# A change to a kernel

A Trainium2 kernel in Tile. Each change is traced through the code before it is run; then its result is given, and at the end why.

## The inputs

From the reference program:

~~~python
D_MODEL = 1024
BATCH = 1
SEQ = 512
DEPTH = 1
DA_HEADS = 4
DA_HEAD_DIM = 64
DA_V_DIM = 2 * DA_HEAD_DIM
DA_QK_WIDTH = DA_HEADS * 2 * DA_HEAD_DIM
DA_WIDTH = DA_HEADS * DA_V_DIM
Q_BLOCK = 128
HB_HEADS = 4
HB_HEAD_DIM = 64
HB_WIDTH = HB_HEADS * HB_HEAD_DIM
MAX_NEG_LOGIT = 80.0
GC_HEADS = 4
GC_KEY_DIM = 32
GC_VAL_DIM = 64
GC_KEY_WIDTH = GC_HEADS * GC_KEY_DIM
GC_WIDTH = GC_HEADS * GC_VAL_DIM
GC_GATE_RANK = 16
GC_GATE_NORMALIZER = 16.0
CHUNK = 64
N_BRANCH = 3
D_FF = 4 * D_MODEL
N_MOD = 6
EPS = 1e-6
IN_SIZES = (DA_QK_WIDTH, DA_QK_WIDTH, DA_WIDTH,
            HB_WIDTH, HB_WIDTH, HB_WIDTH, HB_WIDTH, HB_WIDTH,
            GC_KEY_WIDTH, GC_KEY_WIDTH, GC_WIDTH, GC_WIDTH,
            GC_GATE_RANK, GC_GATE_RANK,
            N_BRANCH * D_MODEL)
D_IN = (2 * DA_QK_WIDTH + DA_WIDTH + 5 * HB_WIDTH + 2 * GC_KEY_WIDTH + 2 * GC_WIDTH
        + 2 * GC_GATE_RANK + N_BRANCH * D_MODEL)
DEPTH_2 = 2
N_MIXERS = 2
N_ATTN_LAYERS = (DEPTH_2 + 1) // 2
def setup_inputs(seed=0):
    out = dict(first_inputs(seed))
    for name, value in second_inputs(seed + 1).items():
        if name != "x":
            out[name + "_2"] = value
    return out
def setup_inputs(seed=0):
    import zlib
    import numpy as np
    out = dict(_drawn_inputs(seed))
    spreads = {}
    factors = {'diff_lambda': 2.667,
     'diff_subln_g': 3.711,
     'hgrn_norm_g': 6.04,
     'gla_gate_b': 8.0,
     'gla_norm_g': 7.155,
     'sgu_ln_g_2': 3.682,
     'sgu_ln_b_2': 21.902,
     'ffn_conv_b_2': 3.491,
     'sgu_b_s_2': 4.88}
    for name, (base, spread) in spreads.items():
        noise = np.random.default_rng([zlib.crc32(name.encode()), seed]).standard_normal(out[name].shape)
        drawn = base * np.exp(spread * noise) if base else spread * noise
        out[name] = __import__('jax').numpy.asarray(drawn.astype(out[name].dtype))
    for name, factor in factors.items():
        out[name] = (out[name] * factor).astype(out[name].dtype)
    return out
~~~

## The kernel

This version passes the check below. Parts that the changes do not touch are left out, as marked.

~~~python
import math
from collections import deque
from contextlib import ExitStack
import concourse.bass as bass
import concourse.tile as tile
from concourse import mybir
from concourse._compat import with_exitstack
F32 = mybir.dt.float32
F32R = mybir.dt.float32r
I32 = mybir.dt.int32
AF = mybir.ActivationFunctionType
ALU = mybir.AluOpType
AX = mybir.AxisListType
PSUM = bass.MemoryType.PSUM
P = 128
S = 512
H = S // 2
D = 1024
KD = D // P
NT = S // P
EPS = 1e-6
STEP = 650
class Block:
    def __init__(self, kt, n):
        self.kt, self.n, self.parts = kt, n, []
    def at(self, k, c0, n):
        off = k * self.n + c0
        sl = slice(off % S, off % S + n)
        return tuple(x[:, sl] for x in self.parts[off // S])
# ... lines 30 to 33 left out
class Weights:
    PERIOD = 1300
    def __init__(self, core):
        self.c = core
        self.items, self.names = [], {}
        self.raw = {}
# ... lines 40 to 43 left out
        self.live = set()
        self.limit = 2
# ... lines 46 to 55 left out
            t = self.c.raw_p.tile([P, 2048], F32, tag="raw", name="raw")[:, 0:kt * n]
# ... lines 57 to 60 left out
    def begin(self):
# ... lines 62 to 68 left out
        raw, (_, kt, n) = self.raw.pop(i), self.items[i]
        w = self.ready[i] = Block(kt, n)
        end = kt * n
        for a in range(0, end, S):
            self.pieces.append((w, raw[:, a:min(a + S, end)], a + S >= end))
    def tick(self):
        if not self.pieces and len(self.live) < self.limit:
# ... lines 76 to 93 left out
                self.begin()
            self.tick()
        return self.ready[i]
    def done(self, key):
        i = self.names[key]
        self.live.discard(i)
        del self.ready[i]
class Core:
    def __init__(self, ctx, tc, n_slab):
        self.tc, self.nc = tc, tc.nc
        pool = lambda name, bufs, **kw: ctx.enter_context(tc.tile_pool(name=name, bufs=bufs, **kw))
        self.const = pool("const", 1)
        self.raw_p = pool("raw", 2)
        self.slab_p = pool("slab", n_slab)
        self.pad_p = pool("pad", 2)
        self.small_p = pool("small", 8)
# ... lines 110 to 117 stand in the diff
        self.fillers = deque()
        self.late = deque()
# ... lines 120 to 130 stand in the diff
        return (self.small_p if n <= 16 else self.stat_p).tile([P, n], dt, tag=f"sm{n}", name=name)
    def mm(self, name="mm"):
        return self.mm_p.tile([P, S], F32, tag="mm", name=name)
    def mx(self, name="mx"):
        return self.mx_p.tile([P, S], F32, tag="mx", name=name)
    def fill(self, ns):
        while ns > 0 and self.fillers:
            try:
                ns -= next(self.fillers[0])
            except StopIteration:
                self.fillers.popleft()
    def weave(self, chain):
        for ns in chain:
            self.fill(ns)
    def drain(self):
        while self.fillers:
            self.fill(1e9)
    def run(self, gen):
        for _ in gen:
# ... lines 150 to 166 left out
    def tiles(self, tiles, outer=False):
        groups = [tiles] if outer else [[t] for t in tiles]
        for g in groups:
# ... lines 170 to 172 left out
            for k in range(g[0][0]):
                for (nk, f, n, _), p in zip(g, ps):
# ... lines 175 to 177 left out
                    self.W.spend(STEP * n // S)
                    yield STEP * n // S
            for (_, _, n, evac), p in zip(g, ps):
                self.held += 1
                self.later(2 * S // n, lambda p=p, n=n, evac=evac: self.evacuate(evac, p[:, 0:n]))
# ... lines 183 to 186 left out
        mm = self.nc.tensor.matmul
        mm(out, lhsT=l[0], rhs=r[0], start=first, stop=False)
        mm(out, lhsT=l[0], rhs=r[1], start=False, stop=False)
        mm(out, lhsT=l[1], rhs=r[0], start=False, stop=last)
    def fm_tile(self, w, m, x, evac, a=0, b=S):
        return (len(x), lambda k: (w.col(k, m), (x[k][0][:, a:b], x[k][1][:, a:b])), b - a,
                lambda ps: evac(m, ps, slice(a, b)))
    def tok_tile(self, w, t, x, evac):
        ts = slice(t * P, t * P + P)
        return (len(x), lambda k: ((x[k][0][:, ts], x[k][1][:, ts]), w.row(k)), w.n,
                lambda ps: evac(t, ps))
    def fm(self, key, x, evac, a=0, b=S):
        w = self.W.get(key)
        yield from self.tiles([self.fm_tile(w, m, x, evac, a, b) for m in range(w.n // P)])
        self.W.done(key)
    def tok(self, key, x, evac):
        w = self.W.get(key)
        yield from self.tiles([self.tok_tile(w, t, x, evac) for t in range(NT)])
        self.W.done(key)
    def setup(self):
        nc = self.nc
        self.ident = self.const.tile([P, P], F32, name="ident")
# ... lines 209 to 212 left out
        nc.gpsimd.affine_select(out=self.ident, in_=self.ones, pattern=[[-1, P]], base=0, channel_multiplier=1,
# ... lines 214 to 222 left out
    def rows(self, name, loaded):
        t, n = loaded
        ps = self.mx("rows_ps")
        self.nc.tensor.transpose(ps[:, 0:n], t[0:n, 0:P], self.ident[0:n, 0:n])
# ... lines 227 to 229 left out
    def split(self, src, hi, lo):
        self.nc.scalar.copy(hi, src)
# ... lines 232 to 240 left out
    def diag(self, r, n):
        dg = self.slab("dg")
        self.nc.vector.tensor_tensor(
            out=dg[:, 0:n * P].rearrange("p (t c) -> p t c", c=P),
            in0=self.ident.unsqueeze(1).to_broadcast([P, n, P]),
# ... lines 246 to 248 left out
        n = dg.shape[1]
        ps = self.mx("spread")
        self.nc.tensor.matmul(ps[:, 0:n], lhsT=self.ones, rhs=dg, start=True, stop=True)
        return ps[:, 0:n]
    def token_sums(self, acc, a, b):
        ps = self.mx("sums")
        n = (b - a) // P
        for i in range(n):
            self.nc.tensor.matmul(ps[:, i:i + 1], lhsT=acc[:, a + i * P:a + (i + 1) * P], rhs=self.ones[:, 0:1],
                                  start=True, stop=True)
        return ps[:, 0:n]
    def add_square(self, acc, x, ts, first, wait=2):
        nc = self.nc
        if first:
            nc.scalar.activation(out=acc[:, ts], in_=x[:, ts], func=AF.Square)
# ... lines 264 to 270 stand in the diff
        if r_out is not None:
            self.nc.gpsimd.tensor_copy(r_out[:, a // P:(a + H) // P], r)
        return self.diag(r, H // P)
    def skewed(self, n, stages, ns):
        for i in range(n + max(d for d, _ in stages)):
            for d, f in stages:
                if 0 <= i - d < n:
                    f(i - d)
            yield ns
    def plan_out(self, name, w, j0, n):
        if n == 4:
            for cc in range(2):
                self.W.block((name, j0, cc), w, j0, 4, 512 * cc, 512)
        else:
            for cc in range(4):
                self.W.block((name, j0, cc), w, j0, n, 256 * cc, 256)
    def out_part(self, name, j0, hs, put):
        for cc in range(2 if len(hs) == 4 else 4):
            w = self.W.get((name, j0, cc))
            n = w.n // P
            f = lambda m, ps, ts, cc=cc, n=n: put(cc * n + m, ps, ts)
            yield from self.tiles([self.fm_tile(w, m, hs, f) for m in range(n)])
            self.W.done((name, j0, cc))
    def out_half(self, name, j0, hs, put, a):
        w = [self.W.get((name, j0, cc)) for cc in range(2)]
        for cc in range(2):
            f = lambda m, ps, ts, cc=cc: put(cc * 4 + m, ps, ts)
            yield from self.tiles([self.fm_tile(w[cc], m, hs, f, a, a + H) for m in range(4)])
            if a:
# ... lines 300 to 306 stand in the diff
        self.weave(chain(0))
        self.drain()
        self.fillers.append(first(0))
        self.weave(chain(H))
# ... lines 311 to 317 stand in the diff
    def fetch(self):
        x = []
        for k in range(KD):
            x.append(self.slab(f"x{k}"))
            self.nc.gpsimd.dma_start(out=x[k], in_=self.x_dram[k])
        return x
    def scaled_split(self, x, gain, out, ts):
        nc = self.nc
        hi, lo = out[0][:, ts], out[1][:, ts]
        nc.scalar.activation(out=hi, in_=x[:, ts], func=AF.Copy, scale=gain)
        nc.vector.scalar_tensor_tensor(out=lo, in0=x[:, ts], scalar=gain, in1=hi.bitcast(F32), op0=ALU.mult,
                                       op1=ALU.subtract)
class Scan:
    def __init__(self, core, name, dk, escale, gap):
        self.c, self.name, self.dk, self.escale, self.gap = core, name, dk, escale, gap
    def cumulate(self, la_f, la_b, n):
        c, nc = self.c, self.c.nc
        out = {}
        for w, mask in ((64, c.m64), (256, c.m256)):
# ... lines 337 to 339 left out
            ends = c.small(f"ends{w}", S // w)
# ... lines 341 to 344 left out
    def factors(self, t, b):
# ... lines 346 to 349 left out
        G = S // (2 * b)
# ... lines 351 to 355 left out
        add = lambda o, x, y: nc.vector.tensor_tensor(out=o, in0=x, in1=y, op=ALU.add)
# ... lines 357 to 391 left out
    def head(self, h):
        per = P // self.dk
        return h // per, slice((h % per) * self.dk, (h % per + 1) * self.dk)
    def near(self, tiles):
# ... lines 396 to 398 left out
        vh = lambda x: x.rearrange("p (h j t) -> p h j t", j=NT, t=32)
        near = self.near_w = c.slab("near")
        levels = (1, 2, 4, 8, 16)
        qk = [(t["q"], t["ksum"]) for t in tiles]
        for n, b in enumerate((0,) + levels):
            nxt = [self.factors(t, levels[n]) for t in tiles] if n < len(levels) else None
            yield self.gap
            for r in range(per):
                heads = range(r, 4, per)
                ps = c.mx("near_ps")
                for u, h in enumerate(heads):
                    i, pr = self.head(h)
                    q, k = qk[i]
                    for j in range(NT):
                        for g in range(4):
                            ts = slice(j * P + 32 * g, j * P + 32 * g + 32)
                            nc.tensor.matmul(ps[32 * g:32 * g + 32, u * P + j * 32:u * P + j * 32 + 32],
                                             lhsT=k[pr, ts], rhs=q[pr, ts], start=True, stop=True)
                if b == 0:
                    nc.scalar.copy(vh(near)[:, r::per], vh(ps[:, 0:len(heads) * P]))
                else:
                    for u, h in enumerate(heads):
                        nc.vector.copy_predicated(out=vj(near[:, h * P:(h + 1) * P]),
                                                  mask=c.lmask[b].unsqueeze(1).to_broadcast([P, NT, 32]),
                                                  data=vj(ps[:, u * P:(u + 1) * P]))
            qk = nxt
    def far(self, tiles, v):
        c, nc = self.c, self.c.nc
        near = self.near_w
        per = 4 // len(tiles)
        banks = None
        fac = [None] * len(tiles)
        def product(h, pt):
# ... lines 432 to 438 stand in the diff
            for b in (256, 128, 64, 32):
                fac[i][b] = self.factors(tiles[i], b)
                yield self.gap
        yield from prepare(0)
        last = None
        for h in range(4):
# ... lines 445 to 451 stand in the diff
                mm = lambda o, b, ss, ts: nc.tensor.matmul(o, lhsT=fac[i][b][1][pr, ss], rhs=fac[i][b][0][pr, ts],
                                                           start=True, stop=True)
                half = slice(256, 512) if j < 2 else slice(0, 256)
                mm(ps[:, half], 256, js, half)
                oj = slice((j ^ 1) * P, (j ^ 1) * P + P)
                mm(ps[:, oj], 128, js, oj)
                for a in range(2):
                    s0, t0 = j * P + 64 * a, j * P + 64 * (1 - a)
                    o = ps[64 * a:64 * a + 64]
# ... lines 461 to 476 stand in the diff
        yield 1500
        product(*last)
A_Q, A_K, A_V, B_Q, B_FF, B_FB, B_I, B_G = 0, 512, 1024, 1536, 1792, 2048, 2304, 2560
C_Q, C_K, C_V, C_G, C_LR, GATES = 2816, 2944, 3072, 3328, 3584, 3616
class Block1:
    def __init__(self, core, I):
        self.c, self.I = core, I
    def plan(self):
        W, I = self.c.W, self.I
        w = I["w_in"][0]
        for kb in range(4):
            W.block(("first", kb), w, 2 * kb, 2, B_Q, 768)
        for key, c0, n in (("lr", C_LR, 32), ("cqk", C_Q, 256), ("b_i", B_I, 256), ("c_v", C_V, 256), ("b_g", B_G, 256),
                           ("c_g", C_G, 256), ("a_v0", A_V, 256), ("a_v1", A_V + 256, 256), ("a_k0", A_K, 256),
                           ("a_q0", A_Q, 256), ("a_k1", A_K + 256, 256), ("a_q1", A_Q + 256, 256)):
            W.block(key, w, 0, KD, c0, n)
        for br in (1, 2, 0):
            for cc in range(4):
                W.block(("gate", br, cc), w, 0, KD, GATES + br * D + 256 * cc, 256)
# ... lines 496 to 500 left out
        for part in range(2):
            self.c.plan_out("w_out", I["w_out"][0], 4 * part, 4)
# ... lines 503 to 512 left out
        c, nc, I = self.c, self.c.nc, self.I
# ... lines 514 to 531 left out
        c, nc, I = self.c, self.c.nc, self.I
# ... lines 533 to 556 left out
    def masks(self):
        c, nc = self.c, self.c.nc
        for n, w in (("m64", 64), ("m256", 256)):
            m = c.const.tile([P, S], F32, name=n)
# ... lines 561 to 566 left out
        ts = nc.vector.tensor_scalar
        ts(out=xp[:, 0:32], in0=xp[:, 0:32], scalar1=31, scalar2=None, op0=ALU.bitwise_and)
# ... lines 569 to 577 left out
    def ada_loads(self, cb):
        c, nc, I = self.c, self.c.nc, self.I
        out = {}
        for sec in (1, 0):
            c0 = sec * D + cb * S
            for k in range(KD):
                t = c.slab("ada")
                nc.sync.dma_start(out=t, in_=I["ada_w"][0, k * P:(k + 1) * P, c0:c0 + S])
                out[sec, k] = t
        return out
    def ada_early(self, cb, w):
        c, nc = self.c, self.c.nc
        for sec in (1, 0):
# ... lines 591 to 595 left out
            sl = slice(sec * 8 + 4 * cb, sec * 8 + 4 * cb + 4)
            nc.vector.tensor_tensor(out=self.mod[:, sl], in0=ps[:, 0:4], in1=self.ada_b[:, sl], op=ALU.add)
        k4 = slice(4 * cb, 4 * cb + 4)
        nc.vector.scalar_tensor_tensor(out=self.gain1[:, k4], in0=self.mod[:, 8 + 4 * cb:12 + 4 * cb], scalar=1.0,
                                       in1=self.g_mix[:, k4], op0=ALU.add, op1=ALU.mult)
    def ada_late(self, sec):
        c, nc, I = self.c, self.c.nc, self.I
        acc = []
        for cb in range(2):
            c0 = sec * D + cb * S
            a = None
            for k in range(KD):
                t = c.slab("ada")
                nc.gpsimd.dma_start(out=t, in_=I["ada_w"][0, k * P:(k + 1) * P, c0:c0 + S])
                yield 2600
                if a is None:
                    a = c.slab("ada_acc")
                    nc.vector.tensor_scalar(out=a, in0=t, scalar1=self.cond[:, k:k + 1], scalar2=None, op0=ALU.mult)
                else:
                    nc.vector.scalar_tensor_tensor(out=a, in0=t, scalar=self.cond[:, k:k + 1], in1=a, op0=ALU.mult,
                                                   op1=ALU.add)
            acc.append(a)
        yield 600
        ps = c.mx("ada")
        for m in range(8):
            nc.tensor.matmul(ps[:, m:m + 1], lhsT=acc[m // 4][:, m % 4 * P:m % 4 * P + P], rhs=c.ones[:, 0:1],
                             start=True, stop=True)
        sl = slice(sec * 8, sec * 8 + 8)
        nc.vector.tensor_tensor(out=self.mod[:, sl], in0=ps[:, 0:8], in1=self.ada_b[:, sl], op=ALU.add)
# ... lines 625 to 634 stand in the diff
        ada.append(self.ada_loads(1))
        c.setup()
        self.constants()
        ss = [c.small("ss_x", 4) for _ in range(2)]
# ... lines 639 to 645 stand in the diff
        dg = c.diag(r, NT)
        x = []
# ... lines 648 to 654 stand in the diff
        nc.vector.tensor_copy(sp, c.spread(dg))
        self.masks()
        c.store(x)
        banks = [(c.mm if i < 3 else c.mx)(f"first{i}") for i in range(6)]
        self.h = []
        for kb in range(4):
            if kb % 2 == 0:
                self.ada_early(kb // 2, ada[kb // 2])
            w = c.W.get(("first", kb))
            for k in (2 * kb, 2 * kb + 1):
                t = c.slab("hn")
                nc.vector.tensor_tensor(out=t, in0=x[k], in1=sp, op=ALU.mult)
                nc.scalar.activation(out=t, in_=t, func=AF.Identity, scale=self.gain1[:, k:k + 1], bias=self.mod[:, k:k + 1])
                hl = c.pair("h")
                c.split(t, *hl)
# ... lines 670 to 684 left out
        for i in range(4):
            z = c.slab("z")
            if i % 2:
                nc.scalar.copy(z, banks[2 + i])
# ... lines 689 to 701 left out
    def hgrn_inputs(self):
        c, nc = self.c, self.c.nc
        sc = self.scan_b = Scan(c, "b", 64, 1.0, 2600)
        for i in range(2):
# ... lines 706 to 728 left out
            Cf, Xb, _ = t["cum"][64]
# ... lines 730 to 751 left out
    def proj_lr(self):
        c, nc = self.c, self.c.nc
        w = c.W.get("lr")
        ps = c.mm("lr")
# ... lines 756 to 760 left out
        nc.scalar.copy(self.lr[0:32], ps[0:32])
# ... lines 762 to 773 left out
    def proj_values(self, key, name):
        c, nc = self.c, self.c.nc
        v = [c.slab(name + "0"), c.slab(name + "1")]
        setattr(self, name, [v[j // 2][:, j % 2 * 256:j % 2 * 256 + 256] for j in range(NT)])
        yield from c.tok(key, self.h, lambda t, ps: nc.scalar.copy(v[t // 2][:, t % 2 * 256:t % 2 * 256 + 256], ps))
# ... lines 779 to 782 left out
    def proj_a(self):
        c, nc = self.c, self.c.nc
        self.aq, self.ak, self.av = [], [], [c.slab(f"av{t}") for t in range(NT)]
        def put(lst, scale, name):
            def f(m, ps, ts):
                s = c.slab(name)
                nc.scalar.activation(out=s, in_=ps, func=AF.Copy, scale=scale(len(lst)))
                lst.append(s)
            return f
        for i in range(2):
            yield from c.tok(f"a_v{i}", self.h,
                             lambda t, ps, i=i: nc.scalar.copy(self.av[t][:, 256 * i:256 * i + 256], ps))
        for i in range(2):
            yield from c.fm(f"a_k{i}", self.h, put(self.ak, lambda h: 1.0, "ak"))
            yield from c.fm(f"a_q{i}", self.h, put(self.aq, lambda h: 0.125 * 4.0 ** (h + 1), "aq"))
    def scan_out(self, scan, g2, name):
        c, nc = self.c, self.c.nc
        on = []
        for i in range(2):
            bank = scan.banks[i]
            sq, ss = c.slab("sq"), c.small("ss_o", 8)
            nc.scalar.activation(out=sq, in_=bank, func=AF.Square)
            nc.vector.tensor_reduce(out=ss, in_=sq.rearrange("p (h d) -> p h d", d=64), axis=AX.X, op=ALU.add)
# ... lines 806 to 813 left out
        for m in range(2):
            ps = c.mx("oT")
            for t in range(NT):
                nc.tensor.transpose(ps[:, t * P:(t + 1) * P], on[t // 2][:, t % 2 * 256 + m * P:t % 2 * 256 + m * P + P],
                                    c.ident)
# ... lines 819 to 825 left out
        c, nc, I = self.c, self.c.nc, self.I
# ... lines 827 to 836 left out
        ps = c.mx("lam")
# ... lines 838 to 848 left out
    def diff_attention(self):
        c, nc = self.c, self.c.nc
        units = [(qt, h) for qt in range(NT) for h in range(4)]
        p, wt, on, o_ps = {}, {}, [], {}
        def scores(u):
# ... lines 854 to 856 left out
            for i in range(2):
                pr = slice(64 * i, 64 * i + 64)
# ... lines 859 to 867 left out
        def weights(u, den):
# ... lines 869 to 873 left out
        def transposes(u):
            tp = c.mx("wT")
            for j in range(NT):
                nc.tensor.transpose(tp[:, j * P:(j + 1) * P], p[u][0][:, j * P:(j + 1) * P], c.ident)
            wt[u] = c.slab("wT")
            nc.scalar.copy(wt[u], tp)
            del p[u]
        def product(u):
# ... lines 882 to 885 left out
            for j in range(NT):
                nc.tensor.matmul(o_ps[qt][:, h * P:(h + 1) * P], lhsT=w[:, j * P:(j + 1) * P],
                                 rhs=self.av[j][:, h * P:(h + 1) * P], start=j == 0, stop=j == NT - 1)
            if h == 3:
                o = o_ps.pop(qt)
                sq, ss = c.slab("sq"), c.small("ss_a", 4)
                nc.scalar.activation(out=sq, in_=o, func=AF.Square)
                nc.vector.tensor_reduce(out=ss, in_=sq.rearrange("p (h d) -> p h d", d=P), axis=AX.X, op=ALU.add)
# ... lines 894 to 900 left out
        for u in range(N + 3):
# ... lines 902 to 904 left out
            if 1 <= u <= N:
                weights(u - 1, dens.pop(u - 1))
# ... lines 907 to 914 left out
        for h in range(4):
            ps = c.mx("oaT")
            for t in range(NT):
                nc.tensor.transpose(ps[:, t * P:(t + 1) * P], on[t][:, h * P:(h + 1) * P], c.ident)
            o = c.slab("oga")
            nc.scalar.activation(out=o, in_=ps, func=AF.Copy, scale=self.sub8)
            hl = c.pair("oa")
            c.split(o, *hl)
            out.append(hl)
            yield 500
    DIFF_GAP = 2000
    def gate(self, br, cc, th):
        c, nc = self.c, self.c.nc
        def tanh(m, ps, ts):
            t = th[br, 2 * cc + m] = c.slab("gate")
            nc.scalar.activation(out=t, in_=ps, func=AF.Tanh, scale=0.5)
        yield from c.fm(("gate", br, cc), self.h, tanh)
    def merge(self, br, name, th):
        c, nc = self.c, self.c.nc
        for cc in range(4):
            yield from self.gate(br, cc, th)
# ... lines 936 to 942 stand in the diff
                    a = self.merged[2 * cc + m]
                    nc.vector.scalar_tensor_tensor(out=g, in0=g, scalar=1.0, in1=ps, op0=ALU.add, op1=ALU.mult)
                    nc.vector.tensor_tensor(out=a, in0=a, in1=g, op=ALU.add)
            yield from c.fm(("up", br, cc), self.out[name], up)
    def gates_a(self, th):
        for cc in range(4):
            yield from self.gate(0, cc, th)
    def up_a(self, th):
        c, nc = self.c, self.c.nc
        self.ms = [c.pair("m") for _ in range(KD)]
        keys = [("up", 0, 0), ("up", 0, 1)]
        w = [c.W.get(k) for k in keys]
        for a, b in ((0, H), (H, S)):
            def up(cc):
                def f(m, ps, ts):
                    m += 4 * cc
                    g, acc = th[0, m], self.merged[m]
                    nc.vector.scalar_tensor_tensor(out=g[:, ts], in0=g[:, ts], scalar=1.0, in1=ps, op0=ALU.add, op1=ALU.mult)
                    nc.vector.tensor_tensor(out=acc[:, ts], in0=acc[:, ts], in1=g[:, ts], op=ALU.add)
                    c.split(acc[:, ts], self.ms[m][0][:, ts], self.ms[m][1][:, ts])
# ... lines 963 to 967 left out
    def out_put(self):
# ... lines 969 to 973 left out
        def put(last):
            def f(m, ps, ts):
                x = self.x[m]
                nc.vector.scalar_tensor_tensor(out=x[:, ts], in0=ps, scalar=self.gt_half[:, m:m + 1], in1=x[:, ts],
                                               op0=ALU.mult, op1=ALU.add)
                if last:
                    c.add_square(self.xacc, x, ts, m == 0)
            return f
        return put
    def mlp_chain(self, a):
        c, nc = self.c, self.c.nc
        if a == 0:
            nc.vector.scalar_tensor_tensor(out=self.gain2, in0=self.mod[:, 32:40], scalar=1.0, in1=self.g_mlp, op0=ALU.add,
                                           op1=ALU.mult)
            self.h2 = [c.pair("h2") for _ in range(KD)]
        if a == S:
            return
        ts = slice(a, a + H)
# ... lines 992 to 1007 left out
    def mlp_hidden(self, j0):
        c, nc = self.c, self.c.nc
        def put(m, ps, ts):
            if (j0 + m) not in self.hid:
                self.hid[j0 + m] = c.pair("hid")
            hl = self.hid[j0 + m]
            t = c.slab("relu")
            nc.scalar.activation(out=t[:, ts], in_=ps, func=AF.Relu)
            nc.vector.tensor_tensor(out=t[:, ts], in0=t[:, ts], in1=t[:, ts], op=ALU.mult)
            c.split(t[:, ts], hl[0][:, ts], hl[1][:, ts])
        return put
    def mlp_first(self, a):
# ... lines 1020 to 1023 left out
        if a:
            c.W.done(("w1", 0))
            c.W.done(("w1", 2))
    def mlp_put(self, last=None):
        c, nc = self.c, self.c.nc
        def f(m, ps, ts):
            x = self.x[m]
            nc.vector.scalar_tensor_tensor(out=x[:, ts], in0=ps, scalar=self.mod[:, 40 + m:41 + m], in1=x[:, ts],
                                           op0=ALU.mult, op1=ALU.add)
            if last:
                last(m, ts)
        return f
    def mlp(self):
        c = self.c
        for g, (j0, n) in enumerate(self.MLP_GROUPS):
            for j in range(j0, j0 + n, 2):
# ... lines 1040 to 1045 stand in the diff
        return self.c.out_half("w2", 28, [self.hid[i] for i in range(28, 32)], self.mlp_put(last), a)
class Block2:
    def __init__(self, core, I):
        self.c, self.I = core, I
        self.h = None
    FFN_GROUPS = ((0, 6), (6, 6), (12, 6), (18, 4))
    SGU_GROUPS = ((0, 4), (4, 4), (8, 4), (12, 4), (16, 4), (20, 4))
    def plan(self):
        W, I = self.c.W, self.I
        qkv = I["attn_w_qkv_2"][0]
        W.block("s_k", qkv, 0, KD, 1024, 256)
        W.block("s_v", qkv, 0, KD, 1280, 256)
        for g2 in range(2):
            src = qkv[:, 512 * g2:512 * g2 + 512].rearrange("(k p) (a n) -> p k a n", p=P, n=256)
            for rp in range(2):
                W.add(("s_q", g2, rp), [(lambda t, r=r, a=a: t.rearrange("p (k j n) -> p k j n", j=4, n=64)[:, :, 2 * r + a],
# ... lines 1062 to 1077 left out
        W, I = self.c.W, self.I
# ... lines 1079 to 1095 left out
    def load_constants(self):
        c, I = self.c, self.I
# ... lines 1098 to 1108 left out
        for i, x in enumerate(rows):
            t = c.load_rows(f"b2{i}", x, c.nc.gpsimd)
            for _ in range(4):
# ... lines 1112 to 1130 left out
        c, nc, I = self.c, self.c.nc, self.I
# ... lines 1132 to 1153 left out
    def new_h(self):
        c = self.c
        self.h = [c.pair("h") for _ in range(KD)]
        self.sx = c.slab("sx")
        self.rx = c.stat_p.tile([P, NT], F32, tag="rx", name="rx")
        self.xacc = c.slab("xacc")
    def final_put(self, b1):
# ... lines 1161 to 1166 left out
        self.r2 = c.stat_p.tile([P, NT], F32, tag="r2", name="r2")
# ... lines 1168 to 1171 left out
    def final_chain(self, b1, a):
# ... lines 1173 to 1176 left out
        if a < S:
# ... lines 1178 to 1181 left out
        if a == S:
            return
        ts = slice(a, a + H)
        s2 = c.slab("s2")
        nc.scalar.copy(s2[:, ts], c.spread(dg))
# ... lines 1187 to 1193 left out
    def pre_out(self, dg, a, s2=None):
        c, nc = self.c, self.c.nc
        ts, tt = slice(a, a + H), slice(a // P, (a + H) // P)
        sp = c.spread(dg)
        if self.s2 is None:
            nc.scalar.copy(self.sx[:, ts], sp)
        else:
            nc.vector.tensor_tensor(out=self.sx[:, ts], in0=self.s2[:, ts], in1=sp, op=ALU.mult)
            nc.gpsimd.tensor_tensor(out=self.rx[:, tt], in0=self.rx[:, tt], in1=self.r2[:, tt], op=ALU.mult)
    def post_chain(self, post, pre, a):
# ... lines 1204 to 1210 left out
        if a < S:
# ... lines 1212 to 1215 left out
        if a == S:
            return
        ts = slice(a, a + H)
        sy = c.spread(dg)
        yield 650
        def add(k):
            x, y = self.x[k], self.y[k]
            nc.vector.scalar_tensor_tensor(out=y[:, ts], in0=y[:, ts], scalar=post[:, k:k + 1], in1=sy, op0=ALU.mult,
                                           op1=ALU.mult)
            nc.gpsimd.tensor_tensor(out=x[:, ts], in0=x[:, ts], in1=y[:, ts], op=ALU.add)
        def rest(k):
            c.scaled_split(self.x[k], pre[:, k:k + 1], self.h[k], ts)
            c.add_square(self.xacc, self.x[k], ts, k == 0)
        yield from c.skewed(KD, [(0, add), (2, rest)], 800)
    def y_put(self, first, last, bias=None):
# ... lines 1231 to 1237 stand in the diff
                else:
                    nc.scalar.activation(out=y[:, ts], in_=ps, func=AF.Identity, bias=bias[:, m:m + 1])
            else:
                y = self.y[m]
                nc.vector.tensor_tensor(out=y[:, ts], in0=y[:, ts], in1=ps, op=ALU.add)
            if last:
                c.add_square(self.yacc, y, ts, m == 0)
        return f
    def swa_first(self, a):
        c, nc = self.c, self.c.nc
        wk, wv = c.W.get("s_k"), c.W.get("s_v")
        if a == 0:
            self.kT = [c.slab("sk0"), c.slab("sk1")]
            v = [c.slab("sv0"), c.slab("sv1")]
            self.v = [v[t // 2][:, t % 2 * 256:t % 2 * 256 + 256] for t in range(NT)]
# ... lines 1253 to 1264 left out
    def swa_q(self):
        c, nc = self.c, self.c.nc
        for g2 in range(2):
            for rp in range(2):
                w = c.W.get(("s_q", g2, rp))
                def put(m, ps, ts, no=4 * g2 + 2 * rp):
                    q = c.slab("sq")
                    nc.vector.tensor_tensor(out=q, in0=ps, in1=self.sx, op=ALU.mult)
                    nc.scalar.activation(out=q, in_=q, func=AF.Identity, scale=0.125, bias=self.b_q8[:, no + m:no + m + 1])
                    self.qT[no + m] = q
                yield from c.tiles([c.fm_tile(w, m, self.h, put) for m in range(2)])
                c.W.done(("s_q", g2, rp))
    def swa_heads(self, g2, gap):
        c, nc = self.c, self.c.nc
        o = [c.slab(f"so{t}") for t in range(NT)]
# ... lines 1280 to 1282 left out
        def scores(u):
# ... lines 1284 to 1288 left out
            pr = slice(64 * a, 64 * a + 64)
# ... lines 1290 to 1303 left out
            two = slice(4 * a + 2 * n2, 4 * a + 2 * n2 + 2)
            nc.vector.tensor_scalar(out=neg[:, two], in0=mx[:, two], scalar1=self.sink[:, hd:hd + 1], scalar2=-1.0,
                                    op0=ALU.max, op1=ALU.mult)
            for n in (2 * n2, 2 * n2 + 1):
                j = slice(4 * a + n, 4 * a + n + 1)
                nc.scalar.activation(out=part(s[u], n), in_=part(s[u], n), func=AF.Exp, bias=neg[:, j], accum_out=den[:, j])
        def transposes(u):
            i, a, n2 = units[u]
            tp = c.mx("spT")
            for n in (2 * n2, 2 * n2 + 1):
                for kb in (n - 1, n):
                    if kb >= 0:
                        col = n % 2 * 256 + (kb - n + 1) * P
                        nc.tensor.transpose(tp[:, col:col + P], s[u][:, col:col + P], c.ident)
            lo = P if n2 == 0 else 0
            pT[u] = c.slab("pT")
            nc.scalar.copy(pT[u][:, lo:], tp[:, lo:])
            del s[u]
        def product(u):
# ... lines 1323 to 1333 left out
            if a == 1 and n2 == 1:
                _, neg, den = st.pop(i)
                es = c.small("ses", 8)
                v2 = lambda x: x.rearrange("p (a n) -> p a n", a=2)
                sk = self.sink[:, 8 * g2 + i:8 * g2 + i + 5:4].unsqueeze(2).to_broadcast([P, 2, NT])
# ... lines 1339 to 1343 left out
                for n in range(NT):
# ... lines 1345 to 1360 left out
        for m in range(4):
            ps = c.mx("soT")
            for t in range(NT):
                nc.tensor.transpose(ps[:, t * P:(t + 1) * P], o[t][:, m * P:(m + 1) * P], c.ident)
# ... lines 1365 to 1376 left out
    def swa_out(self, a):
        return self.c.out_half("s_o", 4, self.o[4:8], self.y_put(False, True), a)
    def sgu_setup(self):
        c, nc, I = self.c, self.c.nc, self.I
# ... lines 1381 to 1383 left out
        for i in range(2):
# ... lines 1385 to 1398 left out
            for g in range(4):
                nc.tensor.transpose(ps[:, g * P:(g + 1) * P], ws[:, g * P:(g + 1) * P], c.ident)
# ... lines 1401 to 1415 left out
    def sgu_first(self, a):
        c = self.c
        if a == 0:
            self.gv = [[] for _ in range(NT)]
            self.st = [c.stat_p.tile([P, 12, 6], F32, tag="bnst", name="bnst") for _ in range(NT)]
        w = [c.W.get(("g_v", cc)) for cc in range(2)]
        yield from c.tiles([c.tok_tile(w[cc], t, self.h, self.sgu_v_put(cc)) for cc in range(2) for t in (a // P, a // P + 1)],
                           outer=True)
# ... lines 1424 to 1431 left out
    def sgu_norm(self):
# ... lines 1433 to 1436 left out
        for t in range(NT):
# ... lines 1438 to 1441 left out
        for i in range(6):
            for t in range(NT):
# ... lines 1444 to 1447 left out
    def sgu_put(self, j0):
        c, nc = self.c, self.c.nc
        def f(m, ps, ts):
# ... lines 1451 to 1455 left out
            gsl = slice(g % 4 * P, g % 4 * P + P)
# ... lines 1457 to 1459 left out
            sp = c.mx("sv")
            for t in range(NT):
                nc.tensor.matmul(sp[:, t * P:(t + 1) * P], lhsT=self.gv[t][j // 4][:, j % 4 * P:j % 4 * P + P],
                                 rhs=self.wsT[g // 4][:, gsl], start=True, stop=True)
            vw = lambda x: x.rearrange("p (t s) -> p t s", s=P)
            sv = c.slab("svs")
            nc.vector.scalar_tensor_tensor(out=vw(sv), in0=vw(sp), scalar=self.ln_g[:, j:j + 1],
                                           in1=tb.unsqueeze(1).to_broadcast([P, NT, P]), op0=ALU.mult, op1=ALU.add)
            nc.vector.tensor_tensor(out=u, in0=u, in1=sv, op=ALU.mult)
            hl = self.hid[j] = c.pair("hid")
            c.split(u, *hl)
        return f
    def sgu_u(self):
        c = self.c
        for g, (j0, n) in enumerate(self.SGU_GROUPS):
# ... lines 1475 to 1480 stand in the diff
        self.yacc = c.slab("yacc")
    def sgu(self):
        c = self.c
# ... lines 1484 to 1489 stand in the diff
    def sgu_out(self, a):
        return self.c.out_half("g_o", 20, [self.hid[i] for i in range(20, 24)], self.y_put(False, True), a)
    def ffn_put(self, L, j):
        c, nc = self.c, self.c.nc
        got = {}
        def f(m, ps, ts):
            a, b = ts.start, ts.stop
            if m == 0:
                if a == 0:
                    self.gp[j] = c.pad_p.tile([P, S + 2], F32, tag="gp", name="gp")
                    nc.gpsimd.memset(self.gp[j][:, 0:2], 0.0)
                gp = self.gp[j]
                nc.vector.tensor_tensor(out=gp[:, 2 + a:2 + b], in0=ps, in1=self.sx[:, ts], op=ALU.mult)
                cw = [self.conv_w[L][k][:, j:j + 1] for k in range(3)]
                g = got[a] = c.slab("cg")
# ... lines 1505 to 1523 left out
        c = self.c
        if a == 0:
            self.hid, self.gp = {}, {}
            self.puts = [self.ffn_put(L, j) for j in range(2)]
        w = [self.ffn_w(L, j) for j in range(2)]
        yield from c.tiles([c.fm_tile(w[j], m, self.h, self.puts[j], a, a + H) for j in range(2) for m in range(2)], outer=True)
        if a:
            c.W.done(("f_i", L, 0))
            c.W.done(("f_i", L, 1))
    def ffn_parts(self, L):
        c = self.c
        for g, (j0, n) in enumerate(self.FFN_GROUPS):
            for j in range(j0, j0 + n):
                if j >= 2:
                    w = self.ffn_w(L, j)
                    put = self.ffn_put(L, j)
# ... lines 1540 to 1545 stand in the diff
                        yield from c.out_part(("f_o", L), p0, hs, self.y_put(g == 1, False))
                    else:
                        yield from self.last_part(p0, hs, g == 1)
    def ffn(self, L):
        c = self.c
        self.y = []
        c.fillers.append(self.ffn_parts(L))
        c.drain()
        self.yacc = c.slab("yacc")
    def ffn_out(self, L, a):
        return self.c.out_half(("f_o", L), 18, [self.hid[i] for i in range(18, 22)], self.y_put(False, True), a)
# ... lines 1557 to 1563 stand in the diff
                if first:
                    nc.scalar.copy(d, ps)
                else:
                    nc.vector.tensor_tensor(out=d, in0=d, in1=ps, op=ALU.add)
            yield from c.tok((("f_o", 1), j0, cc), hs, put)
    def finish(self, out):
        c, nc, I = self.c, self.c.nc, self.I
        L = 1
        gain = [c.slab("gain0"), c.slab("gain1")]
        for i in range(2):
            nc.gpsimd.dma_start(out=gain[i], in_=I["norm_ffn_post_2"][L:L + 1, S * i:S * i + S].to_broadcast([P, S]))
        c.fillers.append(self.ffn_parts(L))
        c.drain()
        c.fillers.append(self.last_part(18, [self.hid[i] for i in range(18, 22)], False))
        c.drain()
        c.flush()
        for t in range(NT):
            ss = c.small("ss_f", 2)
            for i in range(2):
                sq = c.slab("sq")
                nc.scalar.activation(out=sq, in_=self.yt[t][i], func=AF.Square, accum_out=ss[:, i:i + 1])
            nc.vector.tensor_tensor(out=ss[:, 0:1], in0=ss[:, 0:1], in1=ss[:, 1:2], op=ALU.add)
            r = c.rsqrt_mean(ss[:, 0:1], D, 1, "f")
            for i in range(2):
                ps = c.mx("xT")
                for k in range(4):
                    nc.tensor.transpose(ps[:, k * P:(k + 1) * P], self.x[4 * i + k][:, t * P:(t + 1) * P], c.ident)
                yt = self.yt[t][i]
                nc.vector.scalar_tensor_tensor(out=yt, in0=yt, scalar=r[:, 0:1], in1=gain[i], op0=ALU.mult, op1=ALU.mult)
# ... lines 1593 to 1607 stand in the diff
    c.weave(b.hgrn_inputs())
    c.weave(b.scan_b.near(b.tiles_b))
    c.sides.extend([b.ada_late(2), b.ada_late(4), b.ada_late(3), b.ada_late(5)])
    c.weave(b.scan_b.far(b.tiles_b, b.vb))
    c.weave(b.scan_out(b.scan_b, b.gb, "b"))
    c.weave(b.gla_inputs(b.lr))
    c.weave(b.scan_c.near(b.tiles_c))
# ... lines 1615 to 1621 stand in the diff
    c.drain()
    c.fillers.append(b.up_a(th))
# ... lines 1624 to 1631 stand in the diff
    c.turn(lambda a: b.mlp_out(a, last), lambda a: b2.final_chain(b, a), b2.swa_first)
    b2.swa()
    c.turn(b2.swa_out, lambda a: b2.post_chain(b2.mix_post[0], b2.ffn_pre[0], a), lambda a: b2.ffn_first(0, a))
    c.sides.append(b2.sgu_setup())
    b2.ffn(0)
    c.turn(lambda a: b2.ffn_out(0, a), lambda a: b2.post_chain(b2.ffn_post[0], b2.mix_pre[1], a), b2.sgu_first)
    b2.sgu()
    c.turn(b2.sgu_out, lambda a: b2.post_chain(b2.mix_post[1], b2.ffn_pre[1], a), lambda a: b2.ffn_first(1, a))
    b2.finish(out)
_INS = ['x', 'c', 'ada_w', 'ada_b', 'norm_mix_g', 'norm_mlp_g', 'w_in', 'diff_lambda', 'diff_subln_g', 'hgrn_lb_logits',
        'hgrn_norm_g', 'gla_gate_w2', 'gla_gate_b', 'gla_norm_g', 'w_up_a', 'w_up_b', 'w_up_c', 'w_out', 'mlp_w1',
        'mlp_w2', 'final_norm_g', 'attn_w_qkv_2', 'attn_b_qkv_2', 'attn_sinks_2', 'attn_w_o_2', 'attn_b_o_2',
        'sgu_w_in_2', 'sgu_ln_g_2', 'sgu_ln_b_2', 'sgu_w_s_2', 'sgu_b_s_2', 'sgu_w_out_2', 'ffn_w_in_2',
        'ffn_conv_w_2', 'ffn_conv_b_2', 'ffn_w_out_2', 'norm_mix_pre_2', 'norm_mix_post_2', 'norm_ffn_pre_2',
        'norm_ffn_post_2']
def kernel(**inputs):
# ... lines 1648 to 1656 left out
    out = nc.dram_tensor("out", (1, S, D), F32, kind="ExternalOutput").ap()
    with tile.TileContext(nc) as tc:
        tile_two_blocks(tc, aps, out)
    r = run_bass_kernel_spmd(nc, [arrays], core_ids=[0])
    return r.results[0]["out"]
~~~

## The check

Each version is built for the chip and then run in the instruction-level simulator with its race detector on. The run must end, and the outputs must be finite and agree with the reference within bounds. A version can fail by a data race, a semaphore race, a deadlock, NaN or inf, wrong values, a read of memory that it has not written, or a refusal by the build. The simulator fills memory that was never written with NaN and refuses most reads of bytes that still belong to an earlier tile. Tile gives a tile its slot at its first write; tiles of one tag take their slots in the order in which the code first writes them, while other ready work may be reordered; a deadlock over slots is found when the kernel is built.

## Change 1, to the kernel above

~~~diff
--- before.py
+++ after.py
@@ -110,8 +110,6 @@
         self.stat_p = pool("stat", 4)
         self.mm_p = pool("mm", 3, space=PSUM)
         self.mx_p = pool("mx", 5, space=PSUM)
-        self.aux_stack = ctx.enter_context(ExitStack())
-        self.aux_p = None
         dram = pool("dram", 1, space=bass.MemoryType.DRAM)
         self.x_dram = [dram.tile([P, S], F32, name=f"x_dram{k}") for k in range(KD)]
         self.W = Weights(self)
@@ -120,11 +118,6 @@
         self.sides = deque()
         self.steps = 0
         self.held = 0
-    def aux(self, name, bufs):
-        self.aux_stack.close()
-        self.aux_p = self.aux_stack.enter_context(self.tc.tile_pool(name=name, bufs=bufs, reuse_waits="tile"))
-    def acc(self, name):
-        return self.aux_p.tile([P, S], F32, tag="acc", name=name)
     def slab(self, name, dt=F32):
         return self.slab_p.tile([P, S], dt, tag="slab", name=name)
     def small(self, name, n, dt=F32):
@@ -264,7 +257,7 @@
             return
         sq = self.slab("sq")
         nc.scalar.activation(out=sq[:, ts], in_=x[:, ts], func=AF.Square)
-        add = lambda: nc.vector.tensor_tensor(out=acc[:, ts], in0=acc[:, ts], in1=sq[:, ts], op=ALU.add)
+        add = lambda: nc.gpsimd.tensor_tensor(out=acc[:, ts], in0=acc[:, ts], in1=sq[:, ts], op=ALU.add)
         self.later(wait, add) if wait else add()
     def rms(self, acc, a, name, r_out=None):
         r = self.rsqrt_mean(self.token_sums(acc, a, a + H), D, H // P, name)
@@ -300,7 +293,7 @@
                 self.W.done((name, j0, cc))
     def turn(self, out, chain, first):
         self.drain()
-        self.W.limit = 3
+        self.W.limit = 5
         self.fillers.append(out(0))
         self.drain()
         self.fillers.append(out(H))
@@ -311,7 +304,7 @@
         self.drain()
         self.fillers.append(first(H))
         self.weave(chain(S))
-        self.W.limit = 3
+        self.W.limit = 5
     def store(self, x):
         for k in range(KD):
             self.nc.gpsimd.dma_start(out=self.x_dram[k], in_=x[k])
@@ -432,7 +425,7 @@
             for tt in range(NT):
                 for j in range(NT):
                     nc.tensor.matmul(banks[tt // 2][:, tt % 2 * 256 + h * 64:tt % 2 * 256 + h * 64 + 64],
-                                     lhsT=pt[:, j, tt * P:(tt + 1) * P], rhs=v[j][:, h * 64:(h + 1) * 64],
+                                     lhsT=pt[j][:, tt * P:(tt + 1) * P], rhs=v[j][:, h * 64:(h + 1) * 64],
                                      start=j == 0, stop=j == NT - 1)
         def prepare(i):
             fac[i] = {}
@@ -445,7 +438,7 @@
             i, pr = self.head(h)
             if h % per == 0 and i:
                 yield from prepare(i)
-            pt = c.aux_p.tile([P, NT, S], F32, tag="pt", name="pt")
+            pt = [c.slab(f"pt{j}") for j in range(NT)]
             for j in range(NT):
                 ps = c.mx("far_ps")
                 js = slice(j * P, j * P + P)
@@ -461,16 +454,16 @@
                     mm(o[:, t0:t0 + 64], 64, slice(s0, s0 + 64), slice(t0, t0 + 64))
                     mm(o[:, s0:s0 + 64], 32, slice(s0, s0 + 64), slice(s0, s0 + 64))
                 if j % 2:
-                    nc.vector.tensor_copy(pt[:, j], ps)
+                    nc.vector.tensor_copy(pt[j], ps)
                 else:
-                    nc.scalar.copy(pt[:, j], ps)
+                    nc.scalar.copy(pt[j], ps)
+                for g in range(4):
+                    gs = slice(32 * g, 32 * g + 32)
+                    nc.vector.tensor_copy(pt[j][gs, j * P + 32 * g:j * P + 32 * g + 32],
+                                          near[gs, h * P + 32 * j:h * P + 32 * j + 32])
                 if j == 1 and last is not None:
                     product(*last)
                 yield 300
-            blocks = pt.rearrange("p j (i t) -> p (j i) t", t=P)[:, ::NT + 1]
-            for g in range(4):
-                gs = slice(32 * g, 32 * g + 32)
-                nc.vector.tensor_copy(blocks[gs, :, gs], near[gs, h * P:(h + 1) * P].rearrange("p (j t) -> p j t", t=32))
             if banks is None:
                 banks = self.banks = [c.mx(f"o_{self.name}{i}") for i in range(2)]
             last = (h, pt)
@@ -625,10 +618,10 @@
     def start(self):
         c, nc, I = self.c, self.c.nc, self.I
         xt = []
-        for i in range(2):
-            t = c.aux_p.tile([P, 2, D], F32, tag="x", name="x_tok")
-            nc.sync.dma_start(out=t, in_=I["x"][0, 2 * P * i:2 * P * (i + 1)].rearrange("(t p) d -> p t d", p=P))
-            xt.append(t)
+        for t in range(NT):
+            xt.append([c.slab("x_tok") for _ in range(2)])
+            for q in range(2):
+                nc.sync.dma_start(out=xt[t][q], in_=I["x"][0, t * P:(t + 1) * P, q * S:(q + 1) * S])
         c.W.load()
         ada = [self.ada_loads(0)]
         c.W.load()
@@ -639,7 +632,7 @@
         for t in range(NT):
             for q in range(2):
                 sq = c.slab("sq")
-                nc.scalar.activation(out=sq, in_=xt[t // 2][:, t % 2, q * S:(q + 1) * S], func=AF.Square,
+                nc.scalar.activation(out=sq, in_=xt[t][q], func=AF.Square,
                                      accum_out=ss[q][:, t:t + 1])
         nc.vector.tensor_tensor(out=ss[0], in0=ss[0], in1=ss[1], op=ALU.add)
         r = c.rsqrt_mean(ss[0], D, NT, "x")
@@ -648,7 +641,7 @@
         for k in range(KD):
             ps = c.mm("xT")
             for t in range(NT):
-                nc.tensor.transpose(ps[:, t * P:(t + 1) * P], xt[t // 2][:, t % 2, k * P:(k + 1) * P], c.ident)
+                nc.tensor.transpose(ps[:, t * P:(t + 1) * P], xt[t][k // 4][:, k % 4 * P:k % 4 * P + P], c.ident)
             x.append(c.slab(f"x{k}"))
             nc.scalar.copy(x[k], ps)
         sp = c.slab("spread_x")
@@ -936,7 +929,7 @@
             def up(m, ps, ts, cc=cc):
                 g = th.pop((br, 2 * cc + m))
                 if br == 1:
-                    a = c.acc("merged")
+                    a = c.slab("merged")
                     self.merged.append(a)
                     nc.vector.scalar_tensor_tensor(out=a, in0=g, scalar=1.0, in1=ps, op0=ALU.add, op1=ALU.mult)
                 else:
@@ -1040,6 +1033,7 @@
                 if j >= 4:
                     yield from c.fm(("w1", j), self.h2, self.mlp_hidden(j))
                 if self.out_after(g, j - j0):
+                    c.W.limit = 4 if g == 4 else 3
                     p0, pn = self.MLP_GROUPS[g - 1]
                     yield from c.out_part("w2", p0, [self.hid.pop(i) for i in range(p0, p0 + pn)], self.mlp_put())
     def mlp_out(self, a, last):
@@ -1231,7 +1225,7 @@
         c, nc = self.c, self.c.nc
         def f(m, ps, ts):
             if first:
-                y = c.acc("y")
+                y = c.slab("y")
                 self.y.append(y)
                 if bias is None:
                     nc.scalar.copy(y[:, ts], ps)
@@ -1475,6 +1469,7 @@
             for cc in range(2):
                 yield from c.fm(("g_u", j0 + 2 * cc), self.h, self.sgu_put(j0 + 2 * cc))
                 if g and cc == (g == 5):
+                    c.W.limit = (2, 2, 2, 3, 3, 4)[g]
                     p0, pn = self.SGU_GROUPS[g - 1]
                     yield from c.out_part("g_o", p0, [self.hid.pop(i) for i in range(p0, p0 + pn)], self.y_put(g == 1, False))
         self.x = c.fetch()
@@ -1484,6 +1479,7 @@
         self.hid, self.y = {}, []
         c.fillers.append(self.sgu_v())
         c.drain()
+        c.W.limit = 2
         c.fillers.append(self.sgu_u())
         c.weave(self.sgu_norm())
         c.drain()
@@ -1540,6 +1536,7 @@
                     yield from c.tiles([c.fm_tile(w, m, self.h, put) for m in range(2)])
                     c.W.done(("f_i", L, j))
                 if self.out_after(g, j - j0):
+                    c.W.limit = 4 if g == 3 else 3
                     p0, pn = self.FFN_GROUPS[g - 1]
                     hs = [self.hid.pop(i) for i in range(p0, p0 + pn)]
                     if L == 0:
@@ -1557,7 +1554,7 @@
     def last_part(self, j0, hs, first):
         c, nc = self.c, self.c.nc
         if first:
-            self.yt = [[c.acc("yt") for _ in range(2)] for _ in range(NT)]
+            self.yt = [[c.slab("yt") for _ in range(2)] for _ in range(NT)]
         for cc in range(4):
             def put(t, ps, cc=cc):
                 d = self.yt[t][cc // 2][:, cc % 2 * 256:cc % 2 * 256 + 256]
@@ -1593,15 +1590,13 @@
                 nc.vector.tensor_tensor(out=yt, in0=yt, in1=ps, op=ALU.add)
                 nc.sync.dma_start(out=out[0, t * P:(t + 1) * P, i * S:(i + 1) * S], in_=yt)
 @with_exitstack
-def tile_two_blocks(ctx: ExitStack, tc: tile.TileContext, I: dict, out: bass.AP, n_slab=76):
+def tile_two_blocks(ctx: ExitStack, tc: tile.TileContext, I: dict, out: bass.AP, n_slab=84):
     c = Core(ctx, tc, n_slab)
     ctx.enter_context(tc.manual_schedule())
     b, b2 = Block1(c, I), Block2(c, I)
     b.plan()
     b2.plan()
-    c.aux("early", 2)
     b.start()
-    c.aux("weights", 2)
     b.out, b.merged, b.hid, th = {}, [], {}, {}
     c.fillers.extend([b.proj_lr(), b.proj_cqk(), b.proj_values("b_i", "vb"), b.proj_values("c_v", "vc"),
                       b.proj_silu("b_g", "gb"), b.proj_silu("c_g", "gc"), b.proj_a()])
@@ -1615,7 +1610,6 @@
     c.weave(b.scan_c.far(b.tiles_c, b.vc))
     c.weave(b.scan_out(b.scan_c, b.gc, "c"))
     c.drain()
-    c.aux("sums", 8)
     b.diff_setup()
     c.fillers.extend([b.merge(1, "b", th), b.merge(2, "c", th), b.gates_a(th)])
     c.weave(b.diff_attention())
@@ -1624,8 +1618,8 @@
     c.drain()
     put = b.out_put()
     c.fillers.append(c.out_part("w_out", 0, b.ms[0:4], put(False)))
+    c.turn(lambda a: c.out_half("w_out", 4, b.ms[4:8], put(True), a), b.mlp_chain, b.mlp_first)
     c.sides.append(b2.load_constants())
-    c.turn(lambda a: c.out_half("w_out", 4, b.ms[4:8], put(True), a), b.mlp_chain, b.mlp_first)
     c.fillers.append(b.mlp())
     c.drain()
     last = b2.final_put(b)
~~~

### Trace

**Step 1. The diff, hunk by hunk.**
- `Core.__init__` and `aux`/`acc`: the aux SBUF pool and its tags `x`, `pt`, `acc` go away.
- `add_square`: the accumulation moves from `nc.vector` to `nc.gpsimd`.
- `turn`: `W.limit` 3 becomes 5, at both places.
- `far`: one `pt` tile `[P, NT, S]` becomes four `[P, S]` slabs, and the near-diagonal copy moves inside the `j` loop.
- `start`: two `[P, 2, D]` tiles become eight slabs `xt[t][q]`; the squares and transposes are reindexed.
- `merge`, `y_put`, `last_part`: `c.acc` becomes `c.slab`.
- `mlp`, `sgu_u`, `sgu`, `ffn_parts`: new limit assignments.
- `n_slab` 76 becomes 84; the `c.aux(...)` calls go; `b2.load_constants()` joins `sides` after the `turn` call.

**Step 2. SBUF space.** A slab is 512 × 4 = 2048 bytes. Old slabs are 76 × 2048 = 155648 bytes. Each old aux pool was 16384 bytes: `x` 2 × 8192, `pt` 2 × 8192, or `acc` 8 × 2048. The sum is 172032, and 84 × 2048 is also 172032. Growth is zero, so an out-of-space refusal has no basis.

**Step 3. The input load.** For t = 0, q = 0 the DMA takes rows 0..127, columns 0..511. For t = 3, q = 1 it takes rows 384..511, columns 512..1023. The old form put token `256*i + t*128 + p` in tile i, plane t, so `xt[t // 2][:, t % 2]` named the same rows. The transpose at k = 5 now reads `xt[t][1][:, 128:256]`, which is feature 640 onward, as the old `5*128` was; k = 7 reads 384..511 of the second half. Every slab is wholly written before its reads. At the start, 8 token slabs plus 32 `ada` slabs leave 44 for the first weights, `sq`, `dg` and eight `x` slabs. The tokens die after the transposes, before the `h` pairs.

**Step 4. The scan blocks in `far`.** Does the per-tile copy reach the same elements? The old view `(j i)` with stride `NT + 1` picks i = j, so block j sits at columns j*128, and `gs` inside it gives `j*P + 32*g`. The new target is `pt[j][gs, j*P + 32*g : +32]`. The old source, reshaped by 32, is `h*P + 32*j`, which is the new slice exactly. For j = 3, g = 3 the target is columns 480..511 on partitions 96..127.

The full-bank copy to `pt[j]` comes first in the code, on ScalarE for even j and VectorE for odd. The near copy overlaps it, so a write-after-write edge is tracked. Input and output both begin at partition 32g, and there is only one tensor input, so the two-input quadrant warning does not apply.

**Step 5. Is the PSUM bank wholly written before that copy?** For j = 0 the 256-level product fills columns 256..511, the 128-level one fills 128..255, and the a-loop fills 64..127 and 0..63 for partitions 0..63 and the mirror for 64..127. All 512 columns are covered. For j = 3 the halves swap and `oj` is 256..383. No unwritten PSUM value is read.

**Step 6. Lifetime of `pt`.** `product(*last)` for head h-1 runs at j = 1 of head h. By then four old and two new slabs are live; its last reader precedes the third new one in the code. The old pool held two 8 KiB tiles, the same eight slabs. The last product runs after `yield 1500` and names `pt[j]` correctly.

**Step 7. GpSimd in `add_square`.** `acc` and `sq` are SBUF fp32 slabs from `c.slab`, so the rule that GpSimd cannot touch PSUM is kept. The first trip writes `acc` by a ScalarE Square, and later trips accumulate in place over the same `ts`. Each core keeps to its own 16 partitions, so successive adds cross no cores. `token_sums` reads `acc` on TensorE through a dependency the framework tracks. With `wait`, `self.later` delays the add, as it did before the change.

**Step 8. The accumulators.** `merged` has 8 tiles, `y` 8, `yt` 4 × 2 = 8. Each set equals the old eight `acc` slots, and 76 + 8 = 84. With unchanged limits the demand would therefore fit wherever the old version fitted. The question left is the raised limit.

**Step 9. Limit 5 inside `turn`.** A block with kt = 8, n = 256 has 2048 columns: four pieces, each an fp32 pair, eight slabs. Five live blocks take 40, where three took 24. In the ffn turn, `out_half` holds `hid` 8, `y` 8, `x` 8 and `yacc` 1, for 25. With 40 weight slabs that is 65. `post_chain` adds `h` up to 16, then `xacc`, `sx` and `dg`, bringing the slabs counted here to 84 before any `sq`, without what `sgu_setup` still holds.

Do these coincide? `h[k]` is first written in `rest(k)`, one k per 800 ns step. The second half of the output costs 2 × 4 × 4 × 325 = 10400 ns, so the first output block is done near 5200 and returns 8 slabs. Its replacement fills by pieces at `PERIOD` 1300. `dg` dies at the spread. This count near k = 7 is close to 84 without a printed overrun; the pacing lines of `tick` and `begin` are left out.

**Step 10. After the turns.** The limit stays 5 until `out_after` sets 3 or 4 before an output part; `sgu` sets 2 first and then rises `(2, 2, 2, 3, 3, 4)` as its `hid` set shrinks. With limit 3 in ffn: `h` 16, `x` 8, `sx` 1, `y` 8 and weights 24 make 57, plus the hidden pairs, temporaries and, in `ffn(0)`, what `sgu_setup` holds. `swa` gets no reset among the printed lines, and its body is largely left out, so its peak under limit 5 cannot be formed.

**Step 11. `load_constants` moved.** Its printed consumers, such as `self.b_q8` in `swa_q`, run after `b.mlp()`. The mlp has hundreds of matmul steps in which sides can advance. The consumption of `sides` lies in left-out lines. Only the time of issue changes.

**Step 12. Weighing.** Indices, coverage and engine legality close by arithmetic. The riskiest new access is the set of `h` slab writes under `self.W.limit = 5`; `n_slab=84` together with the return of output blocks by `W.done` closes it narrowly. A slot deadlock at build in a turn or in `swa` is the chief alternative. The forecast is that the version passes.

Verdict before the run: it passes the check (chance of passing: 70 in 100).

### Result

The version passed the check.

## Why change 1 passed

A near version deadlocked:

~~~text
DeadlockException: Deadlock detected!
Tile svs_16476 (needed by I-16477, InstTensorScalarPtr from kernel.py::1460) is waiting for a slot of tag 'slab' of pool 'slab' (bufs=84); all of that tag's slots are held by bs0_11683, bs1_11684, h_hi_14284, h_hi_14286, h_hi_14288, h_hi_14290, h_hi_14292, h_hi_14294, h_hi_14296, h_hi_14298, h_lo_14285, h_lo_14287, h_lo_14289, h_lo_14291, h_lo_14293, h_lo_14295, h_lo_14297, h_lo_14299, hid_hi_16255, hid_hi_16309, hid_hi_16377, hid_hi_16419, hid_lo_16256, hid_lo_16310, hid_lo_16378, hid_lo_16420, rsum0_11681, rsum1_11682, sx_14300, u_16466, v0_14912, v0_15186, v0_15442, v0_15698, v0_15954, v1_1 [cut]
[cut]
~~~

From that version to this one:

~~~diff
--- before.py
+++ after.py
@@ -1470,5 +1470,5 @@
                 yield from c.fm(("g_u", j0 + 2 * cc), self.h, self.sgu_put(j0 + 2 * cc))
                 if g and cc == (g == 5):
-                    c.W.limit = 4 if g == 5 else 3
+                    c.W.limit = (2, 2, 2, 3, 3, 4)[g]
                     p0, pn = self.SGU_GROUPS[g - 1]
                     yield from c.out_part("g_o", p0, [self.hid.pop(i) for i in range(p0, p0 + pn)], self.y_put(g == 1, False))
@@ -1480,4 +1480,5 @@
         c.fillers.append(self.sgu_v())
         c.drain()
+        c.W.limit = 2
         c.fillers.append(self.sgu_u())
         c.weave(self.sgu_norm())
~~~

The near version stopped in the spatial-gating stretch, where `sgu_u` runs beside `h`, the `gv` tiles and prefetched weights. `turn` leaves `self.W.limit = 5`, and nothing in `sgu_u` lowers it before the first output part at g = 1. The new `c.W.limit = 2`, after `sgu_v` drains, keeps it right.

The near version lacks that line. Its message shows 16 `h` slabs, two `bs`, two `rsum`, `sx`, four `hid` pairs and `u_16466`: 30. Five `v0` are printed; if every token keeps five of six, `v` takes 20, giving 50. The other 34 are cut; prefetched weight blocks, eight slabs each, likely hold most of them (34 is not a multiple of eight). `svs`, needed for the fifth channel, then has no slot, and later weights are freed only by later matmuls.

The tuple guards the next moment. At the g = 1 output part, the 21 fixed slabs that the message prints, 20 `v`, 12 `hid` and 8 `y` make at least 61; two blocks give at least 77, three would give at least 85 of 84 (not run). Each finished group frees four `v`, so the limit can rise.

The rule, from the message and the code: tiles live together in one tag cannot exceed its `bufs`.

On a chip. No chip run of this version is shown, and a pass in the simulator leaves that open.

The trace in hindsight. Steps 2 to 8 hold on recount, but no step decided the real risk. Step 10 came nearest, naming the limits without summing the stretch. Its "as its `hid` set shrinks" is false: output parts at g = 1 to 4 start with 6 pairs and g = 5 with 8; the shrinking set is `v`, four slabs per group. Step 12 places the chief risk "in a turn or in `swa`", closed by `n_slab=84` and `W.done`; the near version has 84 too and stopped at `svs`, in `sgu_put`. Steps 9, 10 and 11 rest on left-out lines (`tick`, `swa`, the use of `sides`). The pass settles those doubts for this build: no slot cycle, and the moved constants arrive in time.

To carry over. When separate tile pools are merged into one tag and a prefetch limit is raised, add up live tiles plus limit × slabs per block in every later phase, including the stretch before that phase first resets the limit.
